# A change to a kernel

A Trainium2 kernel in raw Bass for eight cores. Each change is traced through the code before it is run; then its result is given, and at the end why.

## The inputs

From the reference program:

~~~python
D_MODEL = 1024
BATCH = 8
SEQ = 2048
DEPTH = 2
GRID_W = 64
CTX_LEN = 256
HEAD_DIM = 64
D_MIX = D_MODEL
A_WIDTH = D_MIX // 4
B_WIDTH = 3 * D_MIX // 8
C_WIDTH = D_MIX - A_WIDTH - B_WIDTH
A_BLOCKS = A_WIDTH // HEAD_DIM
B_HEADS = B_WIDTH // HEAD_DIM
C_HEADS = C_WIDTH // HEAD_DIM
CONV_W = 4
CONV_PAD_LEFT = 2
LRU_C = 8.0
GLA_RANK = 16
GLA_TAU = 16.0
CHUNK = 64
D_FF = 4 * D_MODEL
POS_BASE = 10000.0
EPS = 1e-6
SPLIT_SIZES = [A_WIDTH] * 2 + [B_WIDTH] * 4 + [GLA_RANK] + [C_WIDTH] * 4 + [C_HEADS] * 4
D_IN = sum(SPLIT_SIZES)
def setup_inputs(seed: int = 0) -> dict:
    key = jax.random.key(seed)
    ks = jax.random.split(key, 24)
    def nrm(k, shape, s):
        return s * jax.random.normal(k, shape, jnp.float32)
    x = nrm(ks[0], (BATCH, SEQ, D_MODEL), 1.0)
    c = nrm(ks[1], (BATCH, D_MODEL), 1.0)
    ctx = nrm(ks[2], (BATCH, CTX_LEN, D_MODEL), 1.0)
    c_ctx = nrm(ks[3], (D_MODEL,), 1.0)
    ada_w = nrm(ks[4], (DEPTH, D_MODEL, 6 * D_MODEL), D_MODEL ** -0.5)
    ada_b = nrm(ks[5], (DEPTH, 6 * D_MODEL), 0.01)
    norm1_g = 1.0 + nrm(ks[6], (DEPTH, D_MODEL), 0.02)
    norm2_g = 1.0 + nrm(ks[7], (DEPTH, D_MODEL), 0.02)
    w_in = nrm(ks[8], (DEPTH, D_MODEL, D_IN), D_MODEL ** -0.5)
    conv_w = nrm(ks[9], (DEPTH, CONV_W, A_WIDTH), CONV_W ** -0.5)
    conv_b = nrm(ks[10], (DEPTH, A_WIDTH), 0.01)
    lru_gate_w = nrm(ks[11], (DEPTH, 2, 2, A_BLOCKS, HEAD_DIM, HEAD_DIM), HEAD_DIM ** -0.5)
    lru_gate_b = nrm(ks[12], (DEPTH, 2, 2, A_WIDTH), 0.01)
    p = jax.random.uniform(ks[13], (DEPTH, 2, A_WIDTH), jnp.float32, 0.9, 0.999)
    lru_lambda = jnp.log(p) - jnp.log1p(-p)
    gla_w2 = nrm(ks[14], (DEPTH, 2, GLA_RANK, B_WIDTH), GLA_RANK ** -0.5)
    gla_b2 = 2.0 + nrm(ks[15], (DEPTH, 2, B_WIDTH), 0.1)
    i_bias = nrm(ks[16], (DEPTH, 2, C_HEADS), 0.1)
    f_bias = jnp.linspace(3.0, 6.0, C_HEADS, dtype=jnp.float32) + nrm(ks[17], (DEPTH, 2, C_HEADS), 0.1)
    mlstm_gate_b = jnp.stack([i_bias, f_bias], axis=2)
    head_norm_g = 1.0 + nrm(ks[18], (DEPTH, D_MIX), 0.02)
    w_out = nrm(ks[19], (DEPTH, D_MIX, D_MODEL), D_MIX ** -0.5)
    mlp_w1 = nrm(ks[20], (DEPTH, D_MODEL, D_FF), D_MODEL ** -0.5)
    mlp_w2 = nrm(ks[21], (DEPTH, D_FF, D_MODEL), D_FF ** -0.5)
    final_g = 1.0 + nrm(ks[22], (D_MODEL,), 0.02)
    return {"x": x, "c": c, "ctx": ctx, "c_ctx": c_ctx, "ada_w": ada_w, "ada_b": ada_b,
            "norm1_g": norm1_g, "norm2_g": norm2_g, "w_in": w_in, "conv_w": conv_w, "conv_b": conv_b,
            "lru_gate_w": lru_gate_w, "lru_gate_b": lru_gate_b, "lru_lambda": lru_lambda,
            "gla_w2": gla_w2, "gla_b2": gla_b2, "mlstm_gate_b": mlstm_gate_b, "head_norm_g": head_norm_g,
            "w_out": w_out, "mlp_w1": mlp_w1, "mlp_w2": mlp_w2, "final_g": final_g}
~~~

## The kernel

This version passes the check below. Parts that the changes do not touch are left out, as marked.

~~~python
import math
import numpy as np
import concourse.bass as bass
import concourse.mybir as mybir
from concourse.bass_utils import run_bass_kernel_spmd
F32 = mybir.dt.float32
BF16 = mybir.dt.bfloat16
I32 = mybir.dt.int32
AF = mybir.ActivationFunctionType
ALU = mybir.AluOpType
D = 1024
TL = 2048
TC = 256
T = TL + TC
NCH = T // 128
DEPTH = 2
# ... lines 17 to 92 left out
class Sig:
# ... lines 94 to 98 left out
    def up(self, *key):
        self.n += 1
        self.counts[key] = self.n
        return self.sem, 1
    def landed(self, *key):
        self.n += 16
        self.counts[key] = self.n
        return self.sem, 16
    def at(self, *key):
        return self.sem, (self.counts[key] if self.strict else self.counts.get(key, 0))
class Slots:
    def __init__(self):
        self.by = {}
    def swap(self, slot, sig, *key):
        old = self.by.get(slot)
        self.by[slot] = (sig, key)
# ... lines 115 to 118 left out
CHUNKS = [(0, 256, 1)] + [(256 + 512 * i, 512, 0) for i in range(4)]
GROUPS = 8
ORDERS = [list(range(NCH)), [1, 0] + list(range(NCH - 1, 1, -1))]
PASSES = [[(0, 768, [(0, 256, 1), (256, 512, 0)])] + [(t, 768, [(t, 384, 0), (t + 384, 384, 0)]) for t in (768, 1536)],
          [(t, 768, [(t, 384, 0), (t + 384, 384, 0)]) for t in (256, 1024)] + [(1792, 512, [(1792, 512, 0)])]]
# ... lines 124 to 129 stand in the diff
    nc = bass.Bass('TRN2', target_bir_lowering=False)
    def din(name, shape):
        return nc.dram_tensor(name, list(shape), F32, kind='ExternalInput').ap()
    x_d = din('x', [TL, D]); ctx_d = din('ctx', [TC, D]); cc_d = din('cc', [128, 16])
    adaw_d = din('ada_w', [DEPTH, D, 6 * D]); win_d = din('w_in', [DEPTH, D, DIN])
    wg24_d = din('wg24', [DEPTH, D, 120]); sel_d = din('sel', [128, 12 * 128]); gatew_d = din('gatew', [DEPTH, 128, 8 * 128])
    w2_d = din('gla_w2', [DEPTH, 2, 16, 384]); wout_d = din('w_out', [DEPTH, D, D])
    w1_d = din('mlp_w1', [DEPTH, D, DFF]); wm2_d = din('mlp_w2', [DEPTH, DFF, D])
    prm_d = din('prm', [DEPTH, 128, NPRM]); fg_d = din('fg', [128, D]); cst_d = din('cst', [128, NCST])
# ... lines 139 to 143 left out
    at = [base]
    size = {F32: 4, BF16: 2, I32: 4}
    def tile(name, cols, dt=F32, off=None):
        if off is None:
            off = at[0]
            at[0] = off + (cols * size[dt] + 31) // 32 * 32
        assert off + cols * size[dt] <= nc.sbuf_usable_end, (name, off)
        return nc.alloc_sbuf_tensor_at(name, [128, cols], dt, offset=off)[:, :], off
    def v3(ap, b):
        return ap.rearrange('p (a b) -> p a b', b=b)
    def sig(name):
        return Sig(nc, name, counts, strict)
    IDf, _ = tile('IDf', 128)
    CB_, _ = tile('CB', 7 * 128, BF16); CB = v3(CB_, 128)
    IDb, MASKF, MASKB, ONESb, BLK64, EAb, EBb = [CB[:, i, :] for i in range(7)]
    MASKS = [MASKF, MASKB]
    PRM_, _ = tile('PRM', DEPTH * NPRM); PRM = v3(PRM_, NPRM)
    CCT, _ = tile('CCT', 16)
    CCb_, _ = tile('CCb', 16, BF16); CCb = v3(CCb_, 2)
    MOD_, _ = tile('MOD', DEPTH * 96); MOD = MOD_.rearrange('p (l a b) -> p l a b', l=DEPTH, b=2)
    A1_, _ = tile('A1', DEPTH * 16); A1 = A1_.rearrange('p (l a b) -> p l a b', l=DEPTH, b=2)
    A2_, _ = tile('A2', DEPTH * 16); A2 = A2_.rearrange('p (l a b) -> p l a b', l=DEPTH, b=2)
    EPSC, _ = tile('EPSC', 4)
    KAP_, _ = tile('KAP', DEPTH * 8); KAP = KAP_.rearrange('p (l a b) -> p l a b', l=DEPTH, b=2)
    NB_, _ = tile('NB', DEPTH * 18); NB = v3(NB_, 18)
    SS, _ = tile('SS', 4)
    SEL_, _ = tile('SEL', 12 * 128, BF16); SEL = v3(SEL_, 128)
    Wl_, _ = tile('Wl', 8 * 16, BF16); Wl = v3(Wl_, 16)
    W2_, _ = tile('W2', 768, BF16); W2 = W2_[0:16]
    BUF = [tile('BUF%d' % i, 8 * T, BF16) for i in range(2)]
    STREAM = [v3(b[0], T) for b in BUF]
    R = at[0]
    psum = nc.alloc_psum_tensor('psum', [128, 4096], F32)
    def ps(off, n, dt=F32, np_=128):
        if dt == F32:
            return psum[0:np_, off:off + n]
        return psum[0:np_, off:off + (n + 1) // 2].bitcast(dt)[:, 0:n]
    XP = psum[:, 256:256 + T]
    def prm(l, name, i=0):
        o, _ = PC[name]
        return PRM[:, l, o + i:o + i + 1]
    at[0] = R
    H2_, h2_off = tile('H2', 8 * 768, BF16); H2 = v3(H2_, 768)
    A1X, _ = tile('A1X', 8 * 768, BF16)
    RING = [tile('RING%d' % i, 4096, BF16)[0] for i in range(NR)]
    XT1_, _ = tile('XT1', 8 * 768)
    TM = [tile('TM%d' % i, 512)[0] for i in range(2)]
    TN = [tile('TN%d' % i, 512)[0] for i in range(2)]
    RS, _ = tile('RS', 768)
    XT0_, _ = tile('XT0', 8 * 768)
    XT = [v3(XT0_, 768), v3(XT1_, 768)]
    MIXEND = at[0]
    WO_, wo_off = tile('WO', 8 * D, BF16); WO = v3(WO_, D)
    A1Y = [tile('A1Y%d' % i, 24 * 768, BF16, BUF[i][1])[0] for i in range(2)]
    LASTB = v3(tile('LASTB', 4 * T, F32, BUF[(DEPTH - 1 + 1) % 2][1])[0], T // 2)
# ... lines 199 to 204 left out
    at[0] = h2_off
    Wx = [v3(tile('Wx%d' % i, 1024, BF16)[0], 128) for i in range(2)]
    Wga = [v3(tile('Wga%d' % i, 1024, BF16)[0], 128) for i in range(2)]
# ... lines 208 to 214 stand in the diff
        t, off = tile('XC%d' % a, T); XC.append(t)
        Ha.append(tile('Ha%d' % a, T, F32, off)[0])
        t, off = tile('XCb%d' % a, T, BF16); XCb.append(t)
        SQA.append(tile('SQA%d' % a, T, BF16, off)[0])
    RA = [tile('RA%d' % d, T)[0] for d in range(2)]
    IM = [tile('IM%d' % d, T)[0] for d in range(2)]
    E2 = [tile('E2%d' % i, 512)[0] for i in range(2)]
# ... lines 222 to 227 stand in the diff
    VA_, _ = tile('VA', T, BF16); VA = v3(VA_, 128)
    VB_, _ = tile('VB', T, BF16); VB = v3(VB_, 128)
    OUT, _ = tile('OUT', T); PL, _ = tile('PL', T)
    QDs = [tile('QD%d' % i, T, BF16)[0] for i in range(2)]
    KDs = [tile('KD%d' % i, T, BF16)[0] for i in range(2)]
    KTs = [v3(tile('KT0', T, BF16, qb_off)[0], 128), v3(tile('KT1', T, BF16, kb_off)[0], 128)]
    DECs = [tile('DEC%d' % i, NCH)[0] for i in range(2)]
# ... lines 235 to 243 left out
    at[0] = R + 12544
    XL_, _ = tile('XL', 8 * T); XL = v3(XL_, T)
    RSs = [tile('RSs%d' % i, 512)[0] for i in range(2)]
    TMPs = [tile('TMP%d' % i, 512)[0] for i in range(3)]
    CST, _ = tile('CST', NCST)
    PIDX = CST[:, 896:897]; RIDX = CST[:, 897:929]; CIDX = CST[:, 929:993]
    POSR_, _ = tile('POSR', 4 * 32); POSR = v3(POSR_, 32)
    POSC_, _ = tile('POSC', 4 * 64); POSC = v3(POSC_, 64)
    FRQ, _ = tile('FRQ', 2)
    PTI, _ = tile('PTI', 64, I32); PTF, _ = tile('PTF', 64); PTA = [tile('PTA%d' % i, 64)[0] for i in range(8)]
    assert at[0] <= wo_off + 4096
    at[0] = wo_off + 4096
# ... lines 256 to 263 stand in the diff
    d_aw = [sig('d_aw%d' % i) for i in range(3)]
    d_sel = sig('d_sel'); d_w2g = sig('d_w2g'); d_wl = sig('d_wl'); d_w24 = sig('d_w24'); d_gw = sig('d_gw')
    d_wx = [sig('d_wx%d' % i) for i in range(2)]; d_wga = [sig('d_wga%d' % i) for i in range(2)]
    d_wb = {(i, n): sig('d_wb%d%s' % (i, n)) for i in range(2) for n in 'qkvg'}
    d_wo = sig('d_wo'); d_bg = [sig('d_bg%d' % i) for i in range(DEPTH)]; d_ring = [sig('d_ring%d' % i) for i in range(NR)]
    d_out = [sig('d_out%d' % i) for i in range(2)]
    pe_x = sig('pe_x'); pe_ada = sig('pe_ada'); pe_norm = sig('pe_norm'); pe_lr = sig('pe_lr')
    pe_ga = sig('pe_ga'); pe_gp = sig('pe_gp'); pe_mlp = sig('pe_mlp'); pe_fin = sig('pe_fin')
    v_load = sig('v_load'); v_ada = sig('v_ada'); v_norm = sig('v_norm'); v_lr = sig('v_lr')
    v_ga = sig('v_ga'); v_gp = sig('v_gp'); v_mlp = sig('v_mlp'); v_fin = sig('v_fin')
# ... lines 274 to 279 stand in the diff
        return a_ga if g < 2 else a_gp
    def grp_pe(g):
        return pe_ga if g < 2 else pe_gp
    def kind_of(g):
# ... lines 284 to 291 left out
    def sync_program(e):
        e.dma_start(out=CST, in_=cst_d).then_inc(*d_cst.landed())
        for l in range(DEPTH):
            e.dma_start(out=PRM[:, l, :], in_=prm_d[l]).then_inc(*d_prm.landed(l))
        e.dma_start(out=CCT, in_=cc_d).then_inc(*d_cc.landed())
        for it in range(NCH):
            if it >= 3:
                e.wait_ge(*pe_x.at(it - 3, 1))
            src = ctx_d[it * 128:(it + 1) * 128, :] if it < 2 else x_d[(it - 2) * 128:(it - 1) * 128, :]
            e.dma_start(out=ST[it % 3], in_=src).then_inc(*d_st[it % 3].landed(it))
        for c, (t0, n, _) in enumerate(CHUNKS):
# ... lines 303 to 323 left out
    def tensor_program(e):
        banks = Slots()
        def take(b, *freed):
            free(e, banks.swap(b, *freed))
        def chain(out, pairs):
            for i, (lhsT, rhs) in enumerate(pairs):
                inst = e.matmul(out, lhsT=lhsT, rhs=rhs, start=(i == 0), stop=(i == len(pairs) - 1))
            return inst
        e.wait_ge(*d_cst.at())
        e.wait_ge(*v_load.at('cb'))
        for it in range(NCH):
            e.wait_ge(*d_st[it % 3].at(it))
            for half in range(2):
                b = (it * 2 + half) % 4
                take(b, v_load, 'x', it, half)
                for q in range(4):
                    k = half * 4 + q
                    inst = e.transpose(ps(b * 512 + q * 128, 128), ST[it % 3][:, k * 128:(k + 1) * 128], IDf)
# ... lines 342 to 353 left out
        def turn():
# ... lines 355 to 357 left out
            for q in range(4):
                inst = e.transpose(ps(7 * 512 + q * 2, 2), MR[j % 2][0:2, q * 128:(q + 1) * 128], IDf[0:2, 0:2])
# ... lines 360 to 366 left out
                chain(ps(c % 4 * 512, n), [(BLK64, SQ[:, t0:t0 + n])]).then_inc(*pe.up('hn', l, g, c))
        ada(4)
        turn()
        for c, (t0, n, _) in enumerate(CHUNKS):
# ... lines 371 to 374 left out
        for l in range(DEPTH):
            HT = STREAM[l % 2]; Y = STREAM[(l + 1) % 2]
            def proj(W, M, c):
                t0, n, _ = CHUNKS[c]
                return [(W[:, k, 0:M], HT[:, k, t0:t0 + n]) for k in range(8)]
# ... lines 380 to 383 left out
                chain(ps(c % 4 * 512, n, np_=16), proj(Wl, 16, c)).then_inc(*pe_lr.up('lr', l, c))
# ... lines 385 to 400 left out
            def lru_gates(a, blocks):
                for c, (t0, n, _) in enumerate(CHUNKS):
                    e.wait_ge(*g_ga.at('xcb', l, a, c))
                    for d in range(2):
                        for w in range(2):
                            b = d * 2 + w
                            take(b, a_ga, 'sr' if w == 0 else 'si', l, a, c, d)
                            chain(ps(b * 512, n), [(GW[:, a * 4 + d * 2 + w, :], XCb[a][:, t0:t0 + n])]).then_inc(*pe_ga.up('r' if w == 0 else 'i', l, a, c, d))
# ... lines 409 to 418 left out
            if l == 0:
                ada(5)
            lru_gates(1, [0, 0, 0, 0, 0])
            if l == 0:
# ... lines 423 to 429 stand in the diff
                    b = u[0] % 4
                    u[0] += 1
                    take(b, *freed)
                    return b * 512
                wb = WB[g % 2]
                e.wait_ge(*d_wb[g % 2, 'q'].at(l, g))
                for c, (t0, n, _) in enumerate(CHUNKS):
                    b = nxt(a_gp, 'q', l, g, c)
                    chain(ps(b, n), proj(wb['q'], 128, c)).then_inc(*pe_gp.up('q', l, g, c))
                e.wait_ge(*d_wb[g % 2, 'k'].at(l, g))
                for c, (t0, n, _) in enumerate(CHUNKS):
                    b = nxt(v_gp, 'k', l, g, c)
                    chain(ps(b, n), proj(wb['k'], 128, c)).then_inc(*pe_gp.up('k', l, g, c))
                e.wait_ge(*d_wb[g % 2, 'v'].at(l, g))
                for cb in range(0, NCH, 4):
                    b = nxt(v_gp, 'v1', l, g, cb)
                    for c in range(cb, min(cb + 4, NCH)):
                        inst = chain(ps(b + (c - cb) * 128, 128), [(HT[:, k, c * 128:(c + 1) * 128], wb['v'][:, k, :]) for k in range(8)])
                    inst.then_inc(*pe_gp.up('v', l, g, cb))
# ... lines 449 to 468 left out
                for d in range(2):
                    for cb in range(0, NCH, 4):
# ... lines 471 to 475 left out
                        for c in range(cb, min(cb + 4, NCH)):
                            inst = e.transpose(ps(b, 512, BF16)[:, (c - cb) * 128:(c - cb + 1) * 128], KDs[d][:, c * 128:(c + 1) * 128], IDb)
# ... lines 478 to 485 left out
                    e.matmul(ps(2560, 128), lhsT=KDs[d][64:128, t], rhs=QDs[d][64:128, t], start=True, stop=True).then_inc(*pe_gp.up('sc', l, g, d, i))
# ... lines 487 to 494 left out
                def outputs(d, i):
# ... lines 496 to 507 left out
                    s0, s1 = SCbs[d][:, i % 2, 0:128], SCbs[d][:, i % 2, 128:256]
                    inst = chain(ps(b * 512, 128), [(Sbs[d][:, i % 2, :], QDs[d][:, t]), (VA[:, c, :], s0), (VB[:, c, :], s1)])
                    if kd == 1:
                        if i > 0:
                            e.wait_ge(*g_gp.at('nsb', l, g, d, i - 1))
                        inst = chain(ps(b * 512 + 128, 128), [(nSbs[d][:, i % 2, :], QDs[d][:, t]), (EAb, s0), (EBb, s1)])
# ... lines 514 to 531 left out
            def sums2(p):
                for s, (t0, n, _) in enumerate(passes[p][2]):
# ... lines 534 to 536 left out
                    chain(ps(s * 512, n), [(ONESb, H2[:, k, o:o + n]) for k in range(8)]).then_inc(*pe_mlp.up('s2', l, p, s))
            def after(p, f):
                if l < DEPTH - 1:
                    if f == 9:
                        for s, (t0, n, _) in enumerate(passes[p][2]):
                            e.wait_ge(*a_mlp.at('sq1', l, p, s))
                            take(4 + s, a_mlp, 'ln1', l, p, s)
                            chain(ps((4 + s) * 512, n), [(ONESb, Y[:, k, t0:t0 + n]) for k in range(8)]).then_inc(*pe_mlp.up('s1', l, p, s))
                elif f % 5 == 2 and f // 5 < passes[p][1] // 128:
                    j = f // 5
                    if j == 0:
                        e.wait_ge(*v_mlp.at('x', l, p, 7, last_n(l, p)))
                    for half in range(2):
                        b = 4 + j % 2 * 2 + half
                        take(b, a_fin if half else a_fin, 'sq', p, j)
# ... lines 552 to 558 stand in the diff
            for p, (p0, pn, subs) in enumerate(passes):
                ns = len(subs)
                for f in range(32):
                    u = f // 4
# ... lines 563 to 565 left out
                    for s, (t0, n, _) in enumerate(subs):
# ... lines 567 to 570 left out
                        chain(ps(b * 512, n), [(v3(RING[i % NR], 512)[:, k, f % 4 * 128:f % 4 * 128 + 128], H2[:, k, t0 - p0:t0 - p0 + n]) for k in range(8)]).then_inc(*pe_mlp.up('w1', l, p, f, s))
                    if p > 0:
                        after(p - 1, f)
                for q in range(4):
                    for f in range(32):
# ... lines 576 to 579 left out
                        for kt in range(2):
                            for s, (t0, n, _) in enumerate(subs):
# ... lines 582 to 586 left out
                                inst = e.matmul(ps(b * 512, n), lhsT=v3(RING[i % NR], 256)[:, f % 16, kt * 128:(kt + 1) * 128], rhs=a1t(l, f, t0 - p0, n),
# ... lines 588 to 599 left out
    def vector_program(e):
        def tt(out, in0, in1, op):
            return e.tensor_tensor(out=out, in0=in0, in1=in1, op=op)
        def ts(out, in0, s1, s2, op0, op1=None):
# ... lines 604 to 606 left out
        def stt(out, in0, sc, in1, op0, op1):
            return e.scalar_tensor_tensor(out=out, in0=in0, scalar=sc, in1=in1, op0=op0, op1=op1)
        def scan(out, d0, d1, init):
            return e.tensor_tensor_scan(out=out, data0=d0, data1=d1, initial=init, op0=ALU.mult, op1=ALU.add)
# ... lines 611 to 703 left out
        for c, (t0, n, s_) in enumerate(CHUNKS):
# ... lines 705 to 714 left out
        for l in range(DEPTH):
            HT = STREAM[l % 2]; Y = STREAM[(l + 1) % 2]
# ... lines 717 to 726 left out
                e.tensor_copy(out=LRT[:, t0:t0 + n], in_=ps(c % 4 * 512, n, np_=16)).then_inc(*v_lr.up('lr', l, c))
# ... lines 728 to 734 left out
            def conv(a):
                o, _ = PC['convw']
                e.wait_ge(*a_ga.at('id', l, a, 4))
                for c, (t0, n, _) in enumerate(CHUNKS):
                    lo, hi = (0, TC) if c == 0 else (TC, T)
# ... lines 740 to 745 left out
            def recur(a):
                for d in range(2):
# ... lines 748 to 754 left out
                    else:
                        scan(IM[1][:, 0:TC][:, ::-1], RA[1][:, 0:TC][:, ::-1], IM[1][:, 0:TC][:, ::-1], 0.0).then_inc(*v_ga.up('scanc', l, a))
                        e.wait_ge(*v_ga.at('scanc', l, a))
                        scan(IM[1][:, TC:T][:, ::-1], RA[1][:, TC:T][:, ::-1], IM[1][:, TC:T][:, ::-1], IM[1][:, 0:1]).then_inc(*v_ga.up('scan', l, a, 1))
                e.wait_ge(*v_ga.at('scan', l, a, 1))
                tt(Ha[a], IM[0], IM[1], ALU.add).then_inc(*v_ga.up('h', l, a))
# ... lines 761 to 770 left out
            head_norm(l, 0, Ha[0], Y, RSA)
            recur(1)
            head_norm(l, 1, Ha[1], Y, RSA)
            if l == 0:
                e.wait_ge(*v_ada.at('mod', 2 * NADA - 1))
# ... lines 776 to 782 stand in the diff
                    b = u[0] % 4
                    u[0] += 1
                    return b * 512
                for c, (t0, n, _) in enumerate(CHUNKS):
                    e.wait_ge(*pe_gp.at('k', l, g, c))
# ... lines 788 to 791 left out
                for cb in range(0, NCH, 4):
                    nb4 = min(4, NCH - cb)
                    e.wait_ge(*pe_gp.at('v', l, g, cb))
                    e.tensor_copy(out=V1[:, cb:cb + nb4, 0:128], in_=v3(ps(nxt(), nb4 * 128), 128)).then_inc(*v_gp.up('v1', l, g, cb))
                for d in range(2):
                    u[0] += 5
                    for c in range(NCH):
                        plc = PL[:, c * 128:(c + 1) * 128]
                        e.wait_ge(*a_gp.at('pl', l, g, d, 4))
# ... lines 801 to 826 left out
                    e.tensor_copy(out=KTs[1][:, cb:cb + nb4, :], in_=v3(ps(nxt(), nb4 * 128, BF16), 128)).then_inc(*v_gp.up('kt', l, g, cb))
                for d in range(2):
                    if kd == 1:
                        e.memset(nSbs[d], 0.0)
                    inst = e.memset(Sbs[d], 0.0)
# ... lines 832 to 861 left out
                def add(d, i):
# ... lines 863 to 958 left out
    def scalar_program(e):
        def act(out, in_, func, bias=None, scale=None):
            kw = {}
            if bias is not None:
                kw['bias'] = bias
            if scale is not None:
                kw['scale'] = scale
            return e.activation(out=out, in_=in_, func=func, **kw)
# ... lines 967 to 969 left out
        act(FRQ, FRQ, AF.Exp, scale=-math.log(10000.0) / 256.0).then_inc(*a_load.up('frq'))
# ... lines 971 to 993 left out
        for c, (t0, n, s_) in enumerate(CHUNKS):
            e.wait_ge(*v_load.at('x', (t0 + n) // 128 - 1, 1))
            for k in range(8):
                inst = act(STREAM[0][:, k, t0:t0 + n], XL[:, k, t0:t0 + n], AF.Square)
# ... lines 998 to 1001 left out
            rs = RSs[c % 2][:, 0:n]
            act(rs, ps(c % 4 * 512, n), AF.Ln, bias=EPSC[:, 0:1], scale=1.0 / D).then_inc(*a_norm.up('ln', 0, c))
# ... lines 1004 to 1010 left out
        for l in range(DEPTH):
            HT = STREAM[l % 2]; Y = STREAM[(l + 1) % 2]
# ... lines 1013 to 1019 left out
            def conv_middle(a):
                o, _ = PC['convw']
                for c, (t0, n, _) in enumerate(CHUNKS):
                    e.wait_ge(*pe_ga.at('x', l, a, c))
                    act(XC[a][:, t0:t0 + n], XP[:, t0:t0 + n], AF.Identity, bias=prm(l, 'convb', a),
                        scale=PRM[:, l, o + a * 4 + 2:o + a * 4 + 3]).then_inc(*a_ga.up('id', l, a, c))
# ... lines 1026 to 1040 left out
            def roots(a):
                def root(i):
# ... lines 1043 to 1048 left out
                    act(t, t, AF.Exp, scale=0.5).then_inc(*a_ga.up('rt', l, a, d, c))
                for i in range(10):
# ... lines 1051 to 1053 left out
                    act(RA[d][:, t0:t0 + n], RA[d][:, t0:t0 + n], AF.Exp, scale=KAP[:, l, a * 2 + d, 0:1]).then_inc(*a_ga.up('ab', l, a, d, c))
# ... lines 1055 to 1063 left out
            sigmoids(1)
            e.wait_ge(*v_ga.at('h', l, 0))
            e.wait_ge(*g_ga.at('im', l, 1, 4, 1))
            head_norm(l, 0, Ha[0], SQA[0], RSA)
# ... lines 1068 to 1074 stand in the diff
                def nxt():
# ... lines 1076 to 1082 stand in the diff
                u[0] += 10
                t1n = 0
                for d in range(2):
                    nb = NB[:, l, kd * 6 + (g - 2) % 3 * 2 + d:kd * 6 + (g - 2) % 3 * 2 + d + 1]
                    for c, (t0, n, _) in enumerate(CHUNKS):
                        t = T1s[(c + d) % 2][:, 0:n]
                        e.wait_ge(*pe_gp.at('f', l, g, d, c))
                        if c >= 2:
                            e.wait_ge(*a_gp.at('pl', l, g, d, c - 2))
                        elif d == 1:
                            e.wait_ge(*v_gp.at('kd', l, g, 0, 4))
                        act(t, ps(nxt(), n), AF.Exp, bias=nb, scale=-1.0).then_inc(*a_gp.up('sp', l, g, d, c))
                        e.wait_ge(*a_gp.at('sp', l, g, d, c))
                        if d == 1 and c == 0 and kd == 0:
                            e.wait_ge(*a_gp.at('ek', l, g, 0, 4))
                        act(PL[:, t0:t0 + n], t, AF.Ln, bias=EPSC[:, 1:2]).then_inc(*a_gp.up('pl', l, g, d, c))
                    e.wait_ge(*v_gp.at('sc', l, g, d, NCH - 1))
# ... lines 1100 to 1129 left out
                    act(KTs[0][:, cb:cb + nb4, :], v3(ps(nxt(), nb4 * 128, BF16), 128), AF.Copy).then_inc(*a_gp.up('kt', l, g, cb))
# ... lines 1131 to 1158 left out
            def squares(key, p, s, ks):
                t0, n, _ = passes[p][2][s]
                o = t0 - passes[p][0]
                for k in ks:
                    e.wait_ge(*v_mlp.at('xo' if key == '2' else 'x', l, p, k, s))
                    dst = H2[:, k, o:o + n] if key == '2' else Y[:, k, t0:t0 + n]
# ... lines 1165 to 1266 left out
    def gpsimd_program(e):
# ... lines 1268 to 1278 left out
        def group_weights(l, g):
            c0 = (512 if kind_of(g) == 0 else 2064) + (g - 2) % 3 * 128
            for i, n in enumerate('qkvg'):
                e.dma_start(out=WB[g % 2][n], in_=cols(win_d[l], c0 + 384 * i)).then_inc(*d_wb[g % 2, n].landed(l, g))
        def mlp_weights(l, us):
            for u in us:
                if u < 8:
                    e.dma_start(out=w1s_d[l, u], in_=cols(w1_d[l], u * 512, 512)).then_inc(*d_bg[l].landed(u))
                else:
                    q, h = (u - 8) // 2, (u - 8) % 2
                    e.dma_start(out=w2s_d[l, q, :, h * 16:(h + 1) * 16, :],
                                in_=wm2_d[l][h * 2048:(h + 1) * 2048, q * 256:(q + 1) * 256].rearrange('(f p) c -> p f c', p=128)).then_inc(*d_bg[l].landed(u))
# ... lines 1291 to 1327 left out
        for l in range(DEPTH):
            if l > 0:
                e.wait_ge(*pe_gp.at('hn', l - 1, GROUPS - 1, 4))
# ... lines 1331 to 1343 left out
            if l == 0:
                ada(range(19, 24))
            lru_squares(l, 0)
            lru_inputs(l, 1)
# ... lines 1348 to 1366 stand in the diff
                        e.wait_ge(*pe_gp.at('po', l, g, d, i - 1))
                    else:
                        e.wait_ge(*v_gp.at('sbz', l, g))
                    e.tensor_tensor(out=Sbs[d][:, (i + 1) % 2, :], in0=SbFs[d][:, (i + 1) % 2, 0:128], in1=BLK64, op=ALU.mult).then_inc(*g_gp.up('sb', l, g, d, i))
                def nsb(d, i):
                    c = ORDERS[d][i]
                    e.wait_ge(*v_gp.at('r', l, g, d, i))
                    if i >= 1:
                        e.wait_ge(*pe_gp.at('po', l, g, d, i - 1))
                    else:
                        e.wait_ge(*v_gp.at('sbz', l, g))
                    e.tensor_scalar(out=nSbs[d][:, (i + 1) % 2, :], in0=BLK64, scalar1=Rsts[d][:, 128:129], scalar2=DECs[d][:, c:c + 1],
                                    op0=ALU.mult, op1=ALU.mult).then_inc(*g_gp.up('nsb', l, g, d, i))
                def add(d, i):
# ... lines 1381 to 1449 left out
~~~

## The check

Each version is built for the chip and then run in the instruction-level simulator with its race detector on. The run must end, and the outputs must be finite and agree with the reference within bounds. A version can fail by a data race, a semaphore race, a deadlock, NaN or inf, wrong values, a read of memory that it has not written, or a refusal by the build. The simulator fills memory that was never written with NaN and refuses most reads of bytes that still belong to an earlier tile. The race detector takes semaphore waits and drains, with what follows from them, as order. Queue order serves between TensorE's matmuls and transposes, except in the row-tile case below; on another engine it does not order a compute instruction's write after an earlier compute instruction's read, whatever the distance. It also counts as data races, when nothing orders them, two engines on one PSUM bank and 32-partition quadrant, reads included; two matmuls from different row tiles of one tiling mode into one bank and quadrant; and two Pool instructions in which different Q7 cores both read or both write the same 16 partitions, the cores being counted from each operand's start partition. A wait on an engine's compute instruction covers its earlier compute instructions. Most reads of SBUF or PSUM bytes last written under another tensor's name are refused, padding included.

## Change 1, to the kernel above

~~~diff
--- before.py
+++ after.py
@@ -124,6 +124,13 @@
 NADA = 12
 NU = 16
 NR = 3
+NF = 15
+LAG = 8
+RING_AT = [0, 1, 2, 7]
+def tiles_of(c):
+    return [0, 1] if c == 0 else list(range(4 * c - 2, 4 * c + 2))
+def slot_of(d, t):
+    return t if d == 0 else 1 - t if t < 2 else 19 - t
 def ada_l(j):
     return j // NADA, j % NADA
 def program(counts, strict):
@@ -208,7 +215,7 @@
     GW_, _ = tile('GW', 1024, BF16); GW = v3(GW_, 128)
     W24_, _ = tile('W24', 8 * 120, BF16); W24 = v3(W24_, 120)
     LRB, _ = tile('LRB', T, BF16); LRT = LRB[0:16]
-    WB = [{n: v3(tile('WB%d%s' % (i, n), 1024, BF16)[0], 128) for n in 'qkvg'} for i in range(2)]
+    WB = [{n: v3(tile('WB%d%s' % (i, n), 1024, BF16, wo_off + (i * 4 + j) * 2048)[0], 128) for j, n in enumerate('qkvg')} for i in range(2)]
     GRP = at[0]
     XC = []; XCb = []; Ha = []; SQA = []
     for a in range(2):
@@ -222,6 +229,27 @@
     TIo = [tile('TI%d' % i, 512) for i in range(2)]
     TI = [t[0] for t in TIo]; RSA = [tile('RSA%d' % i, 512, F32, TIo[i][1])[0] for i in range(2)]
     assert at[0] <= MIXEND
+    at[0] = GRP
+    NT = NCH - 1
+    GQD = [[tile('GQD%d%d' % (i, d), T, BF16)[0] for d in range(2)] for i in range(2)]
+    GKD = [[tile('GKD%d%d' % (i, d), T, BF16)[0] for d in range(2)] for i in range(2)]
+    GV = [v3(tile('GV%d' % i, T, BF16)[0], 128) for i in range(2)]
+    GU = [tile('GU%d' % d, 64 * NCH)[0] for d in range(2)]
+    GDF = [tile('GDF%d' % d, 64 * NCH)[0] for d in range(2)]
+    GPL = [tile('GPL%d' % d, 512)[0] for d in range(2)]
+    GEN = [[tile('GEN%d%d' % (i, d), 512, BF16)[0] for d in range(2)] for i in range(2)]
+    GEP = [[tile('GEP%d%d' % (i, d), 512, BF16)[0] for d in range(2)] for i in range(2)]
+    GKT = tile('GKT', 1024, BF16)[0].rearrange('p (d t f) -> p d t f', d=2, f=128)
+    GSC = [tile('GSC%d' % i, 512, BF16)[0] for i in range(3)]
+    GZ = [tile('GZ%d' % i, 512)[0] for i in range(2)]
+    GSQ, _ = tile('GSQ', 512, BF16)
+    GRS, _ = tile('GRS', 512)
+    RST, _ = tile('RST', 512, BF16)
+    assert at[0] <= MIXEND
+    at[0] = h2_off
+    GS = [[tile('GS%d%d' % (i, d), 64 * NCH, BF16)[0] for d in range(2)] for i in range(2)]
+    GDC = [[tile('GDC%d%d' % (i, d), NCH)[0] for d in range(2)] for i in range(2)]
+    assert at[0] <= h2_off + 12160
     at[0] = GRP
     Qb, qb_off = tile('Qb', T, BF16); Kb, kb_off = tile('Kb', T, BF16)
     V1_, _ = tile('V1', NCH * 130, BF16); V1 = v3(V1_, 130)
@@ -256,8 +284,8 @@
     ST = [tile('ST%d' % i, D)[0] for i in range(3)]
     at[0] = BUF[1][1] + 2 * T * 2
     AW = [v3(tile('AW%d' % i, 4096, BF16)[0], 512) for i in range(3)]
-    at[0] = BUF[1][1]
-    MR = [tile('MR%d' % i, 512, F32, wo_off + i * 2048)[0] for i in range(2)]
+    MROFF = [wo_off + 16384, BUF[1][1] + 33792]
+    MR = [tile('MR%d' % i, 512, F32, MROFF[i])[0] for i in range(2)]
     d_cst = sig('d_cst'); d_prm = sig('d_prm'); d_cc = sig('d_cc'); d_fg = sig('d_fg')
     d_st = [sig('d_st%d' % i) for i in range(3)]
     d_xs = sig('d_xs'); d_xt = [sig('d_xt%d' % i) for i in range(2)]; d_sp = [sig('d_sp%d' % i) for i in range(2)]
@@ -274,6 +302,8 @@
     a_load = sig('a_load'); a_ada = sig('a_ada'); a_norm = sig('a_norm'); a_lr = sig('a_lr')
     a_ga = sig('a_ga'); a_gp = sig('a_gp'); a_mlp = sig('a_mlp'); a_fin = sig('a_fin')
     g_ga = sig('g_ga'); g_gp = sig('g_gp')
+    pe_at = sig('pe_at'); v_at = sig('v_at'); a_at = sig('a_at'); g_at = sig('g_at')
+    bank = {}
     def grp_v(g):
         return v_ga if g < 2 else v_gp
     def grp_a(g):
@@ -423,7 +453,127 @@
                 ada(3, True)
             head_norm(l, 0, SQA[0])
             head_norm(l, 1, SQA[1])
-            for g in range(2, GROUPS):
+            rn = [0]
+            def item(key, *freed):
+                b = RING_AT[rn[0] % 4]
+                rn[0] += 1
+                take(b, *freed)
+                bank[key] = b * 512
+                return b * 512
+            def decays(n):
+                gi, c = divmod(n, 5)
+                t0, w, _ = CHUNKS[c]
+                if n == 0:
+                    e.wait_ge(*d_w2g.at(l))
+                    e.wait_ge(*v_lr.at('lr', l, 4))
+                for d in range(2):
+                    b = item(('f', l, n, d), a_at, 'sp', l, n, d)
+                    chain(ps(b, w), [(W2[:, d * 384 + gi * 128:d * 384 + (gi + 1) * 128], LRT[:, t0:t0 + w])]).then_inc(*pe_at.up('f', l, n, d))
+            def projected(m, n, freed):
+                gi, c = divmod(n, 5)
+                if c == 0:
+                    e.wait_ge(*d_wb[gi % 2, m].at(l, gi + 2))
+                b = item((m, l, n), *freed)
+                chain(ps(b, CHUNKS[c][1]), proj(WB[gi % 2][m], 128, c)).then_inc(*pe_at.up(m, l, n))
+            def values(n):
+                gi, c = divmod(n, 5)
+                if c == 0:
+                    e.wait_ge(*d_wb[gi % 2, 'v'].at(l, gi + 2))
+                b = item(('v', l, n), a_at, 'v', l, n)
+                for j, t in enumerate(tiles_of(c)):
+                    inst = chain(ps(b + j * 128, 128), [(HT[:, k, t * 128:(t + 1) * 128], WB[gi % 2]['v'][:, k, :]) for k in range(8)])
+                inst.then_inc(*pe_at.up('v', l, n))
+            def turned_keys(n):
+                gi, c = divmod(n, 5)
+                b = item(('kt', l, n), a_at, 'kt', l, n)
+                e.wait_ge(*v_at.at('kd', l, n))
+                for d in range(2):
+                    for j, t in enumerate(tiles_of(c)):
+                        inst = e.transpose(ps(b, 1024, BF16)[:, (d * 4 + j) * 128:(d * 4 + j + 1) * 128], GKD[gi % 2][d][:, t * 128:(t + 1) * 128], IDb)
+                inst.then_inc(*pe_at.up('kt', l, n))
+            def updates(n):
+                gi, c = divmod(n, 5)
+                ts_ = tiles_of(c)
+                b = item(('u', l, n), a_at, 'u', l, n)
+                e.wait_ge(*a_at.at('v', l, n))
+                e.wait_ge(*a_at.at('kt', l, n))
+                for d in range(2):
+                    for j, t in enumerate(ts_):
+                        o = (d * 4 + (j if d == 0 else len(ts_) - 1 - j)) * 64
+                        for h in range(2):
+                            hs = slice(h * 64, h * 64 + 64)
+                            inst = e.matmul(psum[hs, b + o:b + o + 64], lhsT=GKT[:, d, j, hs], rhs=GV[gi % 2][:, t, hs], start=True, stop=True)
+                inst.then_inc(*pe_at.up('u', l, n))
+            def scored(n, j):
+                gi, c = divmod(n, 5)
+                t = tiles_of(c)[j]
+                tok = slice(t * 128, (t + 1) * 128)
+                take(3 + j % 2, v_at, 'm', l, n, j)
+                for d in range(2):
+                    for h in range(2):
+                        hs = slice(h * 64, h * 64 + 64)
+                        inst = e.matmul(ps((3 + j % 2) * 512 + (d * 2 + h) * 128, 128), lhsT=GKD[gi % 2][d][hs, tok], rhs=GQD[gi % 2][d][hs, tok], start=True, stop=True)
+                inst.then_inc(*pe_at.up('sc', l, n, j))
+            def put_out(n, j):
+                gi, c = divmod(n, 5)
+                t = tiles_of(c)[j]
+                tok = slice(t * 128, (t + 1) * 128)
+                b = 5 + n % 2
+                if j == 0:
+                    take(b, v_at, 'z', l, n)
+                if c == 0 and j == 0:
+                    e.wait_ge(*v_at.at('s', l, gi, 1))
+                e.wait_ge(*v_at.at('m', l, n, j))
+                for h in range(2):
+                    hs = slice(h * 64, h * 64 + 64)
+                    pairs = []
+                    for d in range(2):
+                        sl = slot_of(d, t)
+                        if sl > 0:
+                            pairs.append((v3(GS[gi % 2][d], NCH)[hs, :, sl - 1], GQD[gi % 2][d][hs, tok]))
+                        pairs.append((GV[gi % 2][:, t, hs], GSC[j % 3][:, (d * 2 + h) * 128:(d * 2 + h + 1) * 128]))
+                    inst = chain(psum[hs, b * 512 + j * 128:b * 512 + (j + 1) * 128], pairs)
+                inst.then_inc(*pe_at.up('o', l, n, j))
+            def normed(n):
+                w = CHUNKS[n % 5][1]
+                b = item(('hn', l, n), a_at, 'ln', l, n)
+                e.wait_ge(*a_at.at('sq', l, n))
+                chain(ps(b, w), [(BLK64, GSQ[:, 0:w])]).then_inc(*pe_at.up('hn', l, n))
+            for n in range(NF + LAG + 1):
+                on = n - LAG
+                nt = len(tiles_of(on % 5)) if 0 <= on < NF else 0
+                if n < NF:
+                    decays(n)
+                if nt:
+                    scored(on, 0)
+                if 0 <= n - 1 < NF:
+                    projected('k', n - 1, (v_at, 'kd', l, n - 1))
+                if 0 <= on - 1 < NF:
+                    normed(on - 1)
+                if nt:
+                    scored(on, 1)
+                    put_out(on, 0)
+                if 0 <= n - 2 < NF:
+                    turned_keys(n - 2)
+                if 0 <= n - 1 < NF:
+                    projected('q', n - 1, (v_at, 'qd', l, n - 1))
+                if nt > 2:
+                    scored(on, 2)
+                if nt:
+                    put_out(on, 1)
+                if 0 <= n - 2 < NF:
+                    updates(n - 2)
+                if nt > 2:
+                    scored(on, 3)
+                    put_out(on, 2)
+                if 0 <= n - 1 < NF:
+                    values(n - 1)
+                if nt > 2:
+                    put_out(on, 3)
+                if n % 5 == 1 and 0 <= n - 6 < NF:
+                    for m in range(n - 6, n - 1):
+                        projected('g', m, (a_at, 'g', l, m))
+            for g in range(5, GROUPS):
                 kd = kind_of(g)
                 u = [0]
                 def nxt(*freed):
@@ -552,7 +702,7 @@
                         for q in range(4):
                             inst = e.transpose(ps(b * 512 + q * 128, 128), XT[p % 2][:, half * 4 + q, j * 128:(j + 1) * 128], IDf)
                         inst.then_inc(*pe_fin.up(p, j, half))
-            e.wait_ge(*d_wo.at(l))
+            e.wait_ge(*d_wo.at(l, 1))
             e.wait_ge(*grp_v(GROUPS - 1).at('y', l, GROUPS - 1, 4))
             out_proj(0, range(8))
             sums2(0)
@@ -776,7 +926,90 @@
                 scales(0, A2, 'n2g', 4)
                 scales(1, A1, 'n1g', 1)
                 scales(1, A2, 'n2g', 4)
-            for g in range(2, GROUPS):
+            e.wait_ge(*v_ga.at('y', l, 1, 4))
+            e.wait_ge(*pe_ga.at('hn', l, 1, 4))
+            e.memset(RST, 1.0).then_inc(*v_at.up('rst0', l))
+            e.wait_ge(*v_at.at('rst0', l))
+            e.memset(RST[:, 0:512:128], 0.0).then_inc(*v_at.up('rst', l))
+            for i in range(2):
+                for d in range(2):
+                    inst = e.memset(GDC[i][d][:, NT:NCH], 0.0)
+            inst.then_inc(*v_at.up('dz', l))
+            def running(n):
+                w = CHUNKS[n % 5][1]
+                for d in range(2):
+                    p = GPL[d][:, 0:w]
+                    if d == 1:
+                        p = p[:, ::-1]
+                    e.wait_ge(*a_at.at('pl', l, n, d))
+                    if n == 0:
+                        e.wait_ge(*v_at.at('rst', l))
+                    scan(p, RST[:, 0:w], p, 0.0).then_inc(*v_at.up('cs', l, n, d))
+            def keys(n):
+                gi, c = divmod(n, 5)
+                t0, w, _ = CHUNKS[c]
+                e.wait_ge(*pe_at.at('k', l, n))
+                if gi >= 2:
+                    e.wait_ge(*pe_at.at('o', l, n - 10, len(tiles_of(c)) - 1))
+                for d in range(2):
+                    e.wait_ge(*a_at.at('en', l, n, d))
+                    inst = tt(GKD[gi % 2][d][:, t0:t0 + w], ps(bank['k', l, n], w), GEN[n % 2][d][:, 0:w], ALU.mult)
+                inst.then_inc(*v_at.up('kd', l, n))
+            def queries(n):
+                gi, c = divmod(n, 5)
+                t0, w, _ = CHUNKS[c]
+                e.wait_ge(*pe_at.at('q', l, n))
+                for d in range(2):
+                    e.wait_ge(*a_at.at('ep', l, n, d))
+                    inst = stt(GQD[gi % 2][d][:, t0:t0 + w], ps(bank['q', l, n], w), 0.125, GEP[n % 2][d][:, 0:w], ALU.mult, ALU.mult)
+                inst.then_inc(*v_at.up('qd', l, n))
+            def masked(n, j):
+                e.wait_ge(*pe_at.at('sc', l, n, j))
+                i = j % 3
+                if j == 3:
+                    e.wait_ge(*pe_at.at('o', l, n, 0))
+                elif n > 0:
+                    e.wait_ge(*pe_at.at('o', l, n - 1, len(tiles_of((n - 1) % 5)) - 1))
+                tt(GSC[i].rearrange('p (d h t) -> p d h t', d=2, h=2), ps((3 + j % 2) * 512, 512).rearrange('p (d h t) -> p d h t', d=2, h=2),
+                   CB[:, 1:3, :].unsqueeze(2).broadcast_to([128, 2, 2, 128]), ALU.mult).then_inc(*v_at.up('m', l, n, j))
+            def states(gi):
+                for d in range(2):
+                    e.wait_ge(*a_at.at('u', l, 5 * gi + 4))
+                    e.wait_ge(*g_at.at('df', l, gi, d))
+                    if gi >= 2:
+                        e.wait_ge(*pe_at.at('o', l, 5 * gi - 6, 3))
+                    e.tensor_tensor_scan(out=GS[gi % 2][d], data0=GU[d], data1=GDF[d], initial=0.0, op0=ALU.add, op1=ALU.mult).then_inc(*v_at.up('s', l, gi, d))
+            def gated(n):
+                gi, c = divmod(n, 5)
+                t0, w, _ = CHUNKS[c]
+                e.wait_ge(*pe_at.at('o', l, n, len(tiles_of(c)) - 1))
+                e.wait_ge(*a_at.at('sq', l, n))
+                e.wait_ge(*a_at.at('g', l, n))
+                if n >= 2:
+                    e.wait_ge(*g_at.at('y', l, n - 2))
+                stt(GZ[n % 2][:, 0:w], ps((5 + n % 2) * 512, w), prm(l, 'hng', gi + 2), Y[:, gi + 2, t0:t0 + w], ALU.mult, ALU.mult).then_inc(*v_at.up('z', l, n))
+            for n in range(NF + LAG + 1):
+                on = n - LAG
+                nt = len(tiles_of(on % 5)) if 0 <= on < NF else 0
+                if nt:
+                    masked(on, 0)
+                    masked(on, 1)
+                if 0 <= on - 1 < NF:
+                    gated(on - 1)
+                if n < NF:
+                    running(n)
+                if 0 <= n - 1 < NF:
+                    keys(n - 1)
+                if nt > 2:
+                    masked(on, 2)
+                if 0 <= n - 1 < NF:
+                    queries(n - 1)
+                if nt > 2:
+                    masked(on, 3)
+                if n % 5 == 1 and 0 <= n - 6 < NF:
+                    states((n - 6) // 5)
+            e.wait_ge(*g_at.at('y', l, NF - 1))
+            for g in range(5, GROUPS):
                 kd = kind_of(g)
                 u = [5]
                 def nxt():
@@ -1068,7 +1301,110 @@
             roots(1)
             e.wait_ge(*v_ga.at('h', l, 1))
             head_norm(l, 1, Ha[1], SQA[1], RSA)
-            for g in range(2, GROUPS):
+            e.wait_ge(*v_ga.at('y', l, 1, 4))
+            def value_copy(n):
+                gi, c = divmod(n, 5)
+                ts_ = tiles_of(c)
+                e.wait_ge(*pe_at.at('v', l, n))
+                if gi >= 2:
+                    e.wait_ge(*pe_at.at('o', l, n - 10, len(ts_) - 1))
+                act(GV[gi % 2][:, ts_[0]:ts_[-1] + 1, :], v3(ps(bank['v', l, n], len(ts_) * 128), 128), AF.Copy).then_inc(*a_at.up('v', l, n))
+            def softplus(n):
+                gi, c = divmod(n, 5)
+                w = CHUNKS[c][1]
+                for d in range(2):
+                    p = GPL[d][:, 0:w]
+                    e.wait_ge(*pe_at.at('f', l, n, d))
+                    if n >= 1:
+                        e.wait_ge(*a_at.at('dc', l, n - 1))
+                    act(p, ps(bank['f', l, n, d], w), AF.Exp, bias=NB[:, l, gi * 2 + d:gi * 2 + d + 1], scale=-1.0).then_inc(*a_at.up('sp', l, n, d))
+                for d in range(2):
+                    p = GPL[d][:, 0:w]
+                    e.wait_ge(*a_at.at('sp', l, n, d))
+                    act(p, p, AF.Ln, bias=EPSC[:, 1:2]).then_inc(*a_at.up('pl', l, n, d))
+            def exponentials(n):
+                gi, c = divmod(n, 5)
+                w = CHUNKS[c][1]
+                ts_ = tiles_of(c)
+                for d in range(2):
+                    e.wait_ge(*v_at.at('cs', l, n, d))
+                    if n >= 2:
+                        e.wait_ge(*v_at.at('kd', l, n - 2))
+                    act(GEN[n % 2][d][:, 0:w], GPL[d][:, 0:w], AF.Exp, scale=1.0 / 16.0).then_inc(*a_at.up('en', l, n, d))
+                for d in range(2):
+                    if n >= 2:
+                        e.wait_ge(*v_at.at('qd', l, n - 2))
+                    act(GEP[n % 2][d][:, 0:w], GPL[d][:, 0:w], AF.Exp, scale=-1.0 / 16.0).then_inc(*a_at.up('ep', l, n, d))
+                for d in range(2):
+                    ends = v3(GPL[d][:, 0:w], 128)[:, :, 127 if d == 0 else 0]
+                    lo, hi = ts_[0], ts_[-1] + 1
+                    if d == 0:
+                        m = min(hi, NT)
+                        src, dst = ends[:, 0:m - lo], GDC[gi % 2][0][:, lo:m]
+                    else:
+                        s0, s1 = slot_of(1, hi - 1), min(slot_of(1, lo) + 1, NT)
+                        src, dst = ends[:, ::-1][:, 0:s1 - s0], GDC[gi % 2][1][:, s0:s1]
+                    if c == 0 and gi >= 2:
+                        e.wait_ge(*g_at.at('df', l, gi - 2, d))
+                    inst = act(dst, src, AF.Exp, scale=-1.0 / 16.0)
+                inst.then_inc(*a_at.up('dc', l, n))
+            def key_copy(n):
+                ts_ = tiles_of(n % 5)
+                e.wait_ge(*pe_at.at('kt', l, n))
+                if n >= 1:
+                    e.wait_ge(*pe_at.at('u', l, n - 1))
+                nt = len(ts_)
+                src = ps(bank['kt', l, n], 1024, BF16).rearrange('p (d t f) -> p d t f', d=2, f=128)
+                act(GKT[:, :, 0:nt, :], src[:, :, 0:nt, :], AF.Copy).then_inc(*a_at.up('kt', l, n))
+            def update_copy(n):
+                gi, c = divmod(n, 5)
+                ts_ = tiles_of(c)
+                nt = len(ts_)
+                e.wait_ge(*pe_at.at('u', l, n))
+                for d in range(2):
+                    s0 = min(slot_of(d, t) for t in ts_)
+                    if c == 0 and gi >= 1:
+                        e.wait_ge(*v_at.at('s', l, gi - 1, d))
+                    inst = act(v3(GU[d], NCH).rearrange('p f s -> p s f')[:, s0:s0 + nt, :], v3(ps(bank['u', l, n] + d * 256, nt * 64), 64), AF.Copy)
+                inst.then_inc(*a_at.up('u', l, n))
+            def squared(n):
+                w = CHUNKS[n % 5][1]
+                e.wait_ge(*pe_at.at('o', l, n, len(tiles_of(n % 5)) - 1))
+                if n >= 1:
+                    e.wait_ge(*pe_at.at('hn', l, n - 1))
+                act(GSQ[:, 0:w], ps((5 + n % 2) * 512, w), AF.Square).then_inc(*a_at.up('sq', l, n))
+            def factored(n):
+                w = CHUNKS[n % 5][1]
+                r = GRS[:, 0:w]
+                e.wait_ge(*pe_at.at('hn', l, n))
+                if n >= 1:
+                    e.wait_ge(*g_at.at('y', l, n - 1))
+                act(r, ps(bank['hn', l, n], w), AF.Ln, bias=EPSC[:, 0:1], scale=1.0 / 64).then_inc(*a_at.up('ln', l, n))
+                e.wait_ge(*a_at.at('ln', l, n))
+                act(r, r, AF.Exp, scale=-0.5).then_inc(*a_at.up('rs', l, n))
+            for n in range(NF + LAG + 1):
+                on = n - LAG
+                if 0 <= n - 2 < NF:
+                    value_copy(n - 2)
+                if n < NF:
+                    softplus(n)
+                if 0 <= on - 1 < NF:
+                    factored(on - 1)
+                if 0 <= n - 2 < NF:
+                    key_copy(n - 2)
+                if n < NF:
+                    exponentials(n)
+                if 0 <= n - 2 < NF:
+                    update_copy(n - 2)
+                if 0 <= on < NF:
+                    squared(on)
+                if n % 5 == 1 and 0 <= n - 6 < NF:
+                    for m in range(n - 6, n - 1):
+                        gi, c = divmod(m, 5)
+                        t0, w, _ = CHUNKS[c]
+                        e.wait_ge(*pe_at.at('g', l, m))
+                        act(Y[:, gi + 2, t0:t0 + w], ps(bank['g', l, m], w), AF.Silu).then_inc(*a_at.up('g', l, m))
+            for g in range(5, GROUPS):
                 kd = kind_of(g)
                 sc_ = 1.0 / 16.0 if kd == 0 else 1.0
                 u = [0]
@@ -1076,7 +1412,7 @@
                     b = u[0] % 4
                     u[0] += 1
                     return b * 512
-                e.wait_ge(*grp_v(g - 1).at('y', l, g - 1, 4))
+                e.wait_ge(*(g_at.at('y', l, NF - 1) if g == 5 else v_gp.at('y', l, g - 1, 4)))
                 for c, (t0, n, _) in enumerate(CHUNKS):
                     e.wait_ge(*pe_gp.at('q', l, g, c))
                     act(Qb[:, t0:t0 + n], ps(nxt(), n), AF.Copy, scale=0.125).then_inc(*a_gp.up('q', l, g, c))
@@ -1348,19 +1684,44 @@
             lru_squares(l, 1)
             if l == 0:
                 e.wait_ge(*v_ada.at('mod', 2 * NADA - 1))
-            e.dma_start(out=WO, in_=wout_d[l].rearrange('(g p) c -> p g c', p=128)).then_inc(*d_wo.landed(l))
             mlp_weights(l, range(4))
-            for g in range(2, GROUPS):
+            Y = STREAM[(l + 1) % 2]
+            for n in range(NF + LAG + 1):
+                on = n - LAG
+                if n % 5 == 0 and n < NF:
+                    mlp_weights(l, range(4 + n // 5 * 2, 6 + n // 5 * 2))
+                if 0 <= on - 1 < NF:
+                    gi, c = divmod(on - 1, 5)
+                    t0, w, _ = CHUNKS[c]
+                    e.wait_ge(*v_at.at('z', l, on - 1))
+                    e.wait_ge(*a_at.at('rs', l, on - 1))
+                    e.tensor_tensor(out=Y[:, gi + 2, t0:t0 + w], in0=GZ[(on - 1) % 2][:, 0:w], in1=GRS[:, 0:w], op=ALU.mult).then_inc(*g_at.up('y', l, on - 1))
+                if n % 5 == 0 and 0 <= n - 5 < NF:
+                    gi = (n - 5) // 5
+                    for d in range(2):
+                        e.wait_ge(*a_at.at('dc', l, n - 1))
+                        if gi == 0:
+                            e.wait_ge(*v_at.at('dz', l))
+                        else:
+                            e.wait_ge(*v_at.at('s', l, gi - 1, d))
+                        e.tensor_copy(out=v3(GDF[d], NCH), in_=GDC[gi % 2][d].unsqueeze(1).broadcast_to([128, 64, NCH])).then_inc(*g_at.up('df', l, gi, d))
+                if n % 5 == 1 and 0 <= n - 6 < NF:
+                    e.wait_ge(*pe_at.at('g', l, n - 2))
+                    group_weights(l, (n - 6) // 5 + 4)
+            for g in range(5, GROUPS):
                 kd = kind_of(g)
                 mlp_weights(l, range(2 * g, 2 * g + 2))
-                e.wait_ge(*grp_v(g - 1).at('y', l, g - 1, 4))
+                e.wait_ge(*(g_at.at('y', l, NF - 1) if g == 5 else v_gp.at('y', l, g - 1, 4)))
                 e.wait_ge(*v_gp.at('v1', l, g, 16))
                 e.tensor_copy(out=VA[:, :, 0:64], in_=V1[:, :, 0:64])
                 e.tensor_copy(out=VB[:, :, 64:128], in_=V1[:, :, 64:128]).then_inc(*g_gp.up('vb', l, g))
                 e.memset(OUT, 0.0).then_inc(*g_gp.up('oz', l, g))
+                e.wait_ge(*pe_gp.at('g', l, g, 4))
                 if g + 2 < GROUPS:
-                    e.wait_ge(*pe_gp.at('g', l, g, 4))
                     group_weights(l, g + 2)
+                else:
+                    half = slice((g % 2) * 4, (g % 2) * 4 + 4)
+                    e.dma_start(out=WO[:, half, :], in_=wout_d[l].rearrange('(g p) c -> p g c', p=128)[:, half, :]).then_inc(*d_wo.landed(l, g % 2))
                 def sb(d, i):
                     e.wait_ge(*a_gp.at('sbf', l, g, d, i))
                     if i >= 1:
~~~

### Trace

1. Hunks in order.
- Constants: NF=15 work items (3 groups × 5 chunks), LAG=8, ring banks 0,1,2,7, and tile and slot maps.
- WB moves to `wo_off`, eight tiles of 2048 B.
- New tiles start at GRP (GQD, GKD, GV, GU, GDF, GPL, GEN, GEP, GKT, GSC, GZ, GSQ, GRS, RST). GS and GDC start at `h2_off`.
- MR moves to `wo_off + 16384` and into BUF1.
- New semaphores pe_at, v_at, a_at, g_at, and the `bank` dictionary.
- PE: a software pipeline for groups 2 to 4; the old loop starts at 5. The wait on d_wo now uses key (l, 1).
- DVE, ACT and Pool: matching pipelines. On Pool the WO load is split in two halves behind groups 6 and 7.

2. Does WB at `wo_off` fit under WO? WO is 8·1024·2 = 16384 B and WB is 8·2048 = 16384 B. WB[0] covers bytes 0 to 8191 and WB[1] the rest. WO half 0 (4·1024·2 = 8192 B) is loaded in the g=6 trip, and half 1 in g=7, each after `e.wait_ge(*pe_gp.at('g', l, g, 4))`. A wait on a TensorE instruction covers its earlier ones, so the q, k and v reads of that WB are done too. WB also lies over ST. The first calls of group_weights are in lines left out, so that order is not judged.

3. GS and GDC at `h2_off`: GS is 4·64·18·2 = 9216 B and GDC is 4·96 = 384 B, 9600 in all, under 12160. They lie over Wx, Wga and GW. The memset of GDC follows `e.wait_ge(*pe_ga.at('hn', l, 1, 4))`, which comes after the PE reads of those weights. Column 17 is written by this memset before GDF copies it, through 'dz'. Closed.

4. Ring banks. A full round issues f0, f1, k, hn, kt, q, u, v on banks 0,1,2,7 in rotation. Item u takes k's bank, freed by v_at 'kd'. Item kt takes f0's, freed by a_at 'sp'; q takes f1's; v takes hn's, freed by 'ln'. Each `take` waits for the previous owner's reader, so PE does not write under a reader. Bank 3+j%2 is freed by 'm' and bank 5+n%2 by 'z'. 'z' itself waits on a_at 'sq', so ACT and DVE do not read bank 5 or 6 together.

5. Is there a cycle of waits? Round n=8 has on=0. PE: decays(8), scored(0,0), k(7), scored(0,1), put_out(0,0), kt(6), q(7), put_out(0,1), u(6), v(7). DVE: masked(0,0), masked(0,1), running(8), keys(7), queries(7). put_out(0,0) waits on 's' of group 0, which DVE issued at n=6 after 'df' (Pool, n=5) and a_at 'u' 4 (ACT, n=6). In a four-tile round, masked(on,3) waits for o 0, issued before scored(on,3). exponentials(n) needs cs(n), and running(n) needs pl(n). The g projections need five items on four banks; the fifth waits for ACT's first Silu, which depends on nothing later on PE. No cycle in the printed lines.

6. Matmul placement in updates: lhsT GKT[:, d, j, hs] has K=128 and M=64, with output on psum[hs]. All row groups are used and the two heads write different quadrants. No row-tile question arises there.

7. put_out: the GS operands take K=64 at partitions hs, with output on psum[hs]. Head 0 is row tile 0 into quadrants 0 and 1; head 1 is row tile 64 into quadrants 2 and 3. The GV matmuls have K=128, another mode. Two row tiles of one mode never meet in a quadrant there.

8. scored: `e.matmul(ps((3 + j % 2) * 512 + (d * 2 + h) * 128, 128), lhsT=GKD[gi % 2][d][hs, tok], rhs=GQD[gi % 2][d][hs, tok], start=True, stop=True)`. For n=0, j=0:
- d=0, h=0: partitions 0 to 63, row tile 0, K=64, M=128, output on all 128 partitions, columns 1536 to 1663, bank 3.
- d=0, h=1: partitions 64 to 127, row tile 64, the same mode, output on all 128 partitions, columns 1664 to 1791, again bank 3.
- d=1 repeats both at columns 1792 and 1920, still bank 3.
Does anything order h=0 against h=1? `take` runs once, before the loops, and only the last matmul carries an increment; there is no wait between the four.

9. Could disjoint columns or queue order save this? The Trainium skill's PSUM page (memories/02-psum) says that different row tiles may not access one PSUM bank at the same time and that software must keep them apart. It reports that two TensorE writes from different row tiles of one mode into one bank and quadrant raise the collision error, with silently wrong sums at very small widths. Its rule is by bank and quadrant, not by address, so the 128-column offsets do not help. The check's detector likewise withdraws queue order across row tiles. The surviving path of groups 5 to 7 shows a contrast: its upper-half score matmul writes `ps(2560, 128)`, bank 5. Its lower-half partner is left out.

10. The same conflict recurs for every j (bank 3 or 4), every n from 0 to 14 and both layers. It depends on no timing of other engines: the pair is adjacent on PE.

11. Remaining places. The GSC ring of 3: j=3 reuses slot 0 after o 0, and j=0 to 2 wait for the previous item's last o. GEN and GEP have two slots, guarded by 'kd' and 'qd' of n-2. GPL is rewritten after 'dc' of n-1, whose ACT completion covers the earlier 'en' and 'ep' reads. d_wo at (l, 1) is the full sum of both halves, so both have landed. GRS is rewritten after Pool's y of n-1. masked takes one PSUM tensor and one SBUF constant, which is legal on VectorE.

12. Weighing: the waits form no cycle, the new tiles are written before use and the sums that can be formed fit. One fault is certain on every schedule: the two row tiles of `scored` in one bank and the same quadrants, first met at round n=8 of layer 0. Unseen weight loads at start-up are only a possibility. The forecast is a data race on PSUM bank 3 between the two heads' score matmuls.

Verdict before the run: it fails with a data race (chance of passing: 4 in 100).

### Result

The version deadlocked.

~~~text
DeadlockException: Deadlock detected!
simulate(): machine quiescent with 5 timeline(s) still parked — deadlock:
  Core 0: ACT waits for PE, PE waits for ACT.
  Core 0: ACT is stuck at I-27259 (EventSemaphore, just before kernel.py:1199): pe_at (Sem166) is 45 and must be >= 46. PE I-1712 (Matmult, kernel.py:360) would add 1, but comes 8 instructions after I-1704, where PE is stuck; 440 more instructions would add to it.
  Core 0: PE is stuck at I-1704 (EventSemaphore, just before kernel.py:360): a_at (Sem168) is 81 and must be >= 84. ACT I-27260 (Activation, kernel.py:1199) would add 1, but comes 1 instruction after I-27259, where ACT is stuck; 398 more instructions would add to it.
  Core 0: SP is stuck at I-34721 (EventSemaphore, just before kernel.py:346): v_gp (Sem153) is 0 and must be >= 705. DVE I-20535 (TensorCopy, kernel.py:1021) would add 1, but comes 376 instructions after I-20159, where DVE is stuck; 1409 more instructions would add to it.
  Core 0: DVE is stuck at I-20159 (EventSemaphore, just before kernel.py:760): a_at (Sem168) is 81 and must be >= 87. ACT I-27260 (Activation, kernel.py:1199) would add 1, but comes 1 instruction after I-27259, where ACT is stuck; 398 more instructions would add to it.
  Core 0: PL is stuck at I-33017 (EventSemaphore, just before kernel.py:1618): pe_at (Sem166) is 45 and must be >= 47. PE I-1712 (Matmult, kernel.py:360) would add 1, but comes 8 instructions after I-1704, where PE is stuck; 440 more instructions would add to it.
~~~

## Trying a fix

The message's ACT, PE cycle is in round n=6. By that round's end PE has counted 42 on pe_at; g of m=0, 1, 2 make 45, so ACT's wait for 46 is m=3. PE's ring holds kt4, q5, u4, v5, so `projected('g', 3, ...)` needs v5 freed. ACT has counted 78, three Silus make 81, the other two would make 83, and `value_copy(5)`, in ACT's round 7, makes 84: PE's wait. DVE's 87 is 'pl' of n=7; Pool's 47 is g of m=4; SP is downstream. The change's ACT Silu block set it off. Moving the Silus behind the copy of v keeps PE's order. Round 8 hides trace step 8's race: `scored` puts both row tiles in one bank, so a wait between heads is added.

~~~diff
--- before.py
+++ after.py
@@ -510,9 +510,11 @@
                 tok = slice(t * 128, (t + 1) * 128)
                 take(3 + j % 2, v_at, 'm', l, n, j)
-                for d in range(2):
-                    for h in range(2):
-                        hs = slice(h * 64, h * 64 + 64)
+                for h in range(2):
+                    hs = slice(h * 64, h * 64 + 64)
+                    if h == 1:
+                        e.wait_ge(*pe_at.at('sh', l, n, j))
+                    for d in range(2):
                         inst = e.matmul(ps((3 + j % 2) * 512 + (d * 2 + h) * 128, 128), lhsT=GKD[gi % 2][d][hs, tok], rhs=GQD[gi % 2][d][hs, tok], start=True, stop=True)
-                inst.then_inc(*pe_at.up('sc', l, n, j))
+                    inst.then_inc(*pe_at.up('sh' if h == 0 else 'sc', l, n, j))
             def put_out(n, j):
                 gi, c = divmod(n, 5)
@@ -1387,4 +1389,10 @@
                 if 0 <= n - 2 < NF:
                     value_copy(n - 2)
+                if n % 5 == 2 and 0 <= n - 7 < NF:
+                    for m in range(n - 7, n - 2):
+                        gi, c = divmod(m, 5)
+                        t0, w, _ = CHUNKS[c]
+                        e.wait_ge(*pe_at.at('g', l, m))
+                        act(Y[:, gi + 2, t0:t0 + w], ps(bank['g', l, m], w), AF.Silu).then_inc(*a_at.up('g', l, m))
                 if n < NF:
                     softplus(n)
@@ -1399,10 +1407,4 @@
                 if 0 <= on < NF:
                     squared(on)
-                if n % 5 == 1 and 0 <= n - 6 < NF:
-                    for m in range(n - 6, n - 1):
-                        gi, c = divmod(m, 5)
-                        t0, w, _ = CHUNKS[c]
-                        e.wait_ge(*pe_at.at('g', l, m))
-                        act(Y[:, gi + 2, t0:t0 + w], ps(bank['g', l, m], w), AF.Silu).then_inc(*a_at.up('g', l, m))
             for g in range(5, GROUPS):
                 kd = kind_of(g)
~~~

In rounds 7 and 12 ACT copies v5 and v10 before any Silu, so the fourth g gets its bank; the fifth follows the first Silu. In round 17 no copy is due. Every Silu still comes before `softplus`, which frees nothing they need, and before DVE's `gated` of the group, rounds 9, 14 and 19. The PE wait looks only at earlier matmuls. What remains at risk is the part never yet simulated: rounds 8 onward, left-out lines and numerical values. Chance of passing: 66 in 100.

The patched version passed the check.

The pass confirms that the cycle is gone. The two hunks for it were not run apart from the PE wait, so no run proves that wait alone, and the patched version was not run on a chip. By the code the patch removes the cycle, and by the check's rule it removes the row-tile fault. `values(n - 1)` after PE's g loop would also do. PE's 42 is "after v5", not at "that round's end"; round 7 too was unsimulated.

## Why change 1 failed

A semaphore wait holds everything behind it in its engine's stream. A bank's freeing reader must therefore not come, on its own engine, behind a wait for the bank's next owner or a later item. Before the change, groups 2 to 4 ran the per-group loop kept for groups 5 to 7, without this ring.

By the check's rule, row tiles of one mode sharing a bank and quadrant need a wait or an explicit drain between them.

By the code, a chip would hang as well: each engine waits in its own stream for the other's increment. Not run.

The trace in hindsight. Step 5 went wrong. It closed the g projections with "the fifth waits for ACT's first Silu, which depends on nothing later on PE", checking only g4's bank. The banks of g0 to g3 were assumed free. Setting `values(n - 1)` on TensorE beside `value_copy(n - 2)` on ScalarE would have shown that v5 is freed one round too late. So step 5's "No cycle in the printed lines" is false. Step 4 traced the full round without the g items, and step 12 repeated that no cycle exists. Step 12 was also wrong to call the race certain on every schedule and to forecast it as the failure: the cycle stops every schedule before `scored` runs.

The row-tile fault of steps 8 to 10 is real by the check's stated rule and the PSUM page, which reports the collision error and calls for software to keep row tiles apart. But `scored` first runs in round 8, and the failing run stopped in round 6. The patched version waits for 'sh' between the heads, so no run has shown that race itself.

To carry over. When a software pipeline rotates PSUM banks through a ring, number the items in the irregular rounds too, and check for each item that the reader which frees its bank comes, in that engine's program order, before any wait on that item or a later one.
